# A change to a kernel

A Trainium2 kernel in Tile. Each change is traced through the code before it is run; then its result is given, and at the end why.

## The inputs

From the reference program:

~~~python
D_MODEL = 1024
BATCH = 1
SEQ = 512
DEPTH = 2
GRID_W = 64
CTX_LEN = 256
N_MIXERS = 2
N_HEADS = 8
KV_HEADS = 2
GROUP = N_HEADS // KV_HEADS
HEAD_DIM = D_MODEL // N_HEADS
Q_DIM = N_HEADS * HEAD_DIM
KV_DIM = KV_HEADS * HEAD_DIM
AXIS_DIM = HEAD_DIM // 2
AXIS_PAIRS = AXIS_DIM // 2
ROPE_THETA = 10000.0
Q_BLOCK = 128
ATTN_SCALE = 1.0 / math.sqrt(HEAD_DIM)
POOL_WINDOWS = (2, 4, 8, 16)
POOL_GROUPS = len(POOL_WINDOWS)
POOL_CH = D_MODEL // POOL_GROUPS
D_FF = 2816
CONV_W = 3
N_MOD = 6
EPS = 1e-6
kernel_name = "hybrid_attn_pool_convffn_diffusion_trunk"
_drawn_inputs = setup_inputs
def setup_inputs(seed: int = 0) -> dict:
    key = jax.random.key(seed)
    ks = jax.random.split(key, 32)
    f32 = jnp.float32
    n_attn = (DEPTH + N_MIXERS - 1) // N_MIXERS
    n_pool = DEPTH // N_MIXERS
    nrm = lambda k, shape, s: jax.random.normal(k, shape, f32) * s
    gain = lambda k, shape: 1.0 + 0.05 * jax.random.normal(k, shape, f32)
    return {
        "x": nrm(ks[0], (BATCH, SEQ, D_MODEL), 1.0),
        "c": nrm(ks[1], (BATCH, D_MODEL), 1.0),
        "ctx": nrm(ks[2], (BATCH, CTX_LEN, D_MODEL), 1.0),
        "c_ctx": nrm(ks[3], (D_MODEL,), 1.0),
        "w_mod": nrm(ks[4], (DEPTH, D_MODEL, N_MOD * D_MODEL), 0.5 * D_MODEL ** -0.5),
        "b_mod": nrm(ks[5], (DEPTH, N_MOD * D_MODEL), 0.02),
        "g_pre_mix": gain(ks[6], (DEPTH, D_MODEL)),
        "g_post_mix": gain(ks[7], (DEPTH, D_MODEL)),
        "g_pre_ffn": gain(ks[8], (DEPTH, D_MODEL)),
        "g_post_ffn": gain(ks[9], (DEPTH, D_MODEL)),
        "w_qkv": nrm(ks[10], (n_attn, D_MODEL, Q_DIM + 2 * KV_DIM), D_MODEL ** -0.5),
        "g_q": gain(ks[11], (n_attn, HEAD_DIM)),
        "g_k": gain(ks[12], (n_attn, HEAD_DIM)),
        "w_o": nrm(ks[13], (n_attn, Q_DIM, D_MODEL), Q_DIM ** -0.5),
        "w_pool": nrm(ks[14], (n_pool, POOL_GROUPS, POOL_CH, POOL_CH), POOL_CH ** -0.5),
        "b_pool": nrm(ks[15], (n_pool, POOL_GROUPS, POOL_CH), 0.02),
        "pool_scale": gain(ks[16], (n_pool, D_MODEL)),
        "w_up": nrm(ks[17], (DEPTH, D_MODEL, 2 * D_FF), D_MODEL ** -0.5),
        "conv_w": nrm(ks[18], (DEPTH, CONV_W, D_FF), CONV_W ** -0.5),
        "conv_b": nrm(ks[19], (DEPTH, D_FF), 0.02),
        "w_down": nrm(ks[20], (DEPTH, D_FF, D_MODEL), D_FF ** -0.5),
    }
def setup_inputs(seed=0):
    import zlib
    import numpy as np
    out = dict(_drawn_inputs(seed))
    spreads = {}
    factors = {'g_pre_mix': 3.556,
     'g_post_mix': 2.795,
     'g_post_ffn': 2.804,
     'g_q': 8.0,
     'g_k': 8.0,
     'b_pool': 8.0,
     'pool_scale': 4.211,
     'conv_b': 8.0}
    for name, (base, spread) in spreads.items():
        noise = np.random.default_rng([zlib.crc32(name.encode()), seed]).standard_normal(out[name].shape)
        drawn = base * np.exp(spread * noise) if base else spread * noise
        out[name] = __import__('jax').numpy.asarray(drawn.astype(out[name].dtype))
    for name, factor in factors.items():
        out[name] = (out[name] * factor).astype(out[name].dtype)
    return out
~~~

## The kernel

This version passes the check below.

~~~python
import math
from contextlib import ExitStack
import numpy as np
import concourse.bass as bass
import concourse.tile as tile
from concourse import mybir
from concourse._compat import with_exitstack
from concourse.masks import make_identity
F32 = mybir.dt.float32
F32R = mybir.dt.float32r
AF = mybir.ActivationFunctionType
ALU = mybir.AluOpType
AX = mybir.AxisListType
P = 128
D = 1024
SEQ = 512
CTX = 256
KT = D // P
TT = SEQ // P
CT = CTX // P
H = 8
KV = 2
GRP = H // KV
HD = 128
NK = SEQ + CTX
NKT = NK // P
DFF = 2816
FT = DFF // P
GRID_W = 64
THETA = 10000.0
EPS = 1e-6
SCALE = 1.0 / math.sqrt(HD)
WINDOWS = (2, 4, 8, 16)
HALO = 8
BW = 3 * P + 2 * HALO
NSLOT = 64
@with_exitstack
def trunk(ctx: ExitStack, tc: tile.TileContext, a, out: bass.AP):
    nc = tc.nc
    V, S, G, T = nc.vector, nc.scalar, nc.gpsimd, nc.tensor
    const = ctx.enter_context(tc.tile_pool(name="const", bufs=1))
    wp = ctx.enter_context(tc.tile_pool(name="wp", bufs=5))
    work = ctx.enter_context(tc.tile_pool(name="work", bufs=4))
    small = ctx.enter_context(tc.tile_pool(name="small", bufs=4))
    dram = ctx.enter_context(tc.tile_pool(name="dram", bufs=2, space=bass.MemoryType.DRAM))
    def psum_pool(name):
        return tc.tile_pool(name=name, bufs=1, space=bass.MemoryType.PSUM, reuse_waits="tile")
    banks = ExitStack()
    psum = banks.enter_context(psum_pool("psum0"))
    bank_ = [psum.tile([P, 512], F32, name=f"b{i}") for i in range(8)]
    def bank(i):
        return bank_[i]
    base = nc.bump_sbuf(NSLOT * 2048)[0]
    def place(name, i, shape, dt=F32R):
        return nc.alloc_sbuf_tensor_at(name, [P, *shape], dt, offset=base + int(i * 2048)).ap()
    def slots(name, i, n, dt=F32R):
        return place(name, i, (n, 512), dt)
    def flat(z):
        return z.rearrange("p a b -> p (a b)")
    def rows(name, i, n=2, dt=F32):
        return flat(slots(name, i, n, dt))
    def F(z):
        return z.bitcast(F32)
    ident = const.tile([P, P], F32, name="ident")
    make_identity(nc, ident)
    mhalf = const.tile([P, 8], F32, name="mhalf")
    G.memset(mhalf, -0.5)
    ones = const.tile([33, P], F32R, name="ones")
    one32 = slots("one32", 16, 1, F32)[:33, 0, :P]
    V.memset(one32, 1.0)
    V.tensor_copy(ones, one32)
    gcols = const.tile([P, 4, 2, KT], F32, name="gcols")
    bmod = const.tile([P, 2, 6, KT], F32, name="bmod")
    convc = const.tile([P, 2, FT, 4], F32, name="convc")
    mods = const.tile([P, 2, 6, KT], F32, name="mods")
    cmods = const.tile([P, 2, KT], F32, name="cmods")
    Acol = const.tile([P, 2, 2, KT], F32, name="Acol")
    Acx = const.tile([P, KT], F32, name="Acx")
    Gcol = const.tile([P, 2, 2, KT], F32, name="Gcol")
    scrow = rows("scrow", 60)
    Grow = const.tile([P, D], F32, name="Grow")
    cvt = slots("cvt", 62, 2, F32)
    h32 = const.tile([P, KT, P], F32, name="h32")
    x = [const.tile([P, D], F32, name=f"x{t}") for t in range(TT)]
    def mm3(ps, lhs, rhs, first, last):
        (lh, ll), (rh, rl) = lhs, rhs
        T.matmul(ps, lh, rh, start=first, stop=False)
        T.matmul(ps, lh, rl, start=False, stop=False)
        T.matmul(ps, ll, rh, start=False, stop=last)
    def split(hi, lo, src):
        S.copy(hi, src)
        V.tensor_sub(lo, src, F(hi))
    def load_raw(src):
        raw = wp.tile([P, 1024], F32, tag="raw", name="raw", bufs=2)
        nc.sync.dma_start(out=raw, in_=src)
        return raw
    def load_w(src, n, dst=None):
        raw = load_raw(src)
        if dst is None:
            hi = wp.tile([P, 1024], F32R, tag="whi", name="whi")
            lo = wp.tile([P, 1024], F32R, tag="wlo", name="wlo")
        else:
            hi, lo = dst
        split(hi, lo, raw)
        return tuple(z.rearrange("p (a b) -> p a b", a=n) for z in (hi, lo))
    def row_tile(name):
        return work.tile([P, D], F32, tag="row", name=name)
    def power(v, n):
        r = small.tile([P, 4], F32, tag="rr", name="rr")
        G.tensor_tensor(r[:, :n], v, mhalf[:, :n], op=ALU.pow)
        return r[:, :n]
    def rstd(ss, n, dim):
        v = small.tile([P, 4], F32, tag="rv", name="rv")
        V.tensor_scalar(v[:, :n], ss, 1.0 / dim, EPS, op0=ALU.mult, op1=ALU.add)
        return power(v[:, :n], n)
    def rstd_halves(src, junk):
        ss = small.tile([P, 2], F32, tag="ss2", name="ss2")
        v = small.tile([P, 2], F32, tag="rv2", name="rv2")
        for c in range(2):
            S.activation(junk[:, c * 512:(c + 1) * 512], src[:, c * 512:(c + 1) * 512], AF.Square,
                         accum_out=ss[:, c:c + 1])
        V.tensor_scalar(v[:, 0:1], ss[:, 0:1], 1.0 / D, EPS, op0=ALU.mult, op1=ALU.add)
        V.tensor_scalar(v[:, 1:2], ss[:, 1:2], 1.0 / D, v[:, 0:1], op0=ALU.mult, op1=ALU.add)
        return power(v[:, 1:2], 1)
    def rstd_row(src, junk):
        ss = small.tile([P, 1], F32, tag="ss", name="ss")
        S.activation(junk, src, AF.Square, accum_out=ss)
        return rstd(ss, 1, D)
    mjunk = rows("mjunk", 50)
    def mod_chunk(i, v, j, ctxrow=None):
        raw = load_raw(a["w_mod"][i, v, j])
        bias = bmod[:, i, v, j:j + 1]
        if ctxrow is not None:
            V.tensor_tensor_reduce(mjunk, raw, ctxrow, 1.0, bias, ALU.mult, ALU.add, cmods[:, v, j:j + 1])
        V.tensor_tensor_reduce(raw, raw, scrow, 1.0, bias, ALU.mult, ALU.add, mods[:, i, v, j:j + 1])
    def mod_vector(i, v, then=None):
        def last():
            mod_chunk(i, v, KT - 1)
            if then is not None:
                then()
        return [lambda j=j: mod_chunk(i, v, j) for j in range(KT - 1)] + [last]
    def gain_col(i, n):
        V.scalar_tensor_tensor(Acol[:, i, n, :], mods[:, i, 3 * n + 1, :], 1.0, gcols[:, n, i, :],
                               op0=ALU.add, op1=ALU.mult)
    def gate_col(i, n):
        V.tensor_mul(Gcol[:, i, n, :], mods[:, i, 3 * n + 2, :], gcols[:, 2 + n, i, :])
    def to_row(dst, col):
        d = dram.tile([KT, P], F32, tag="bounce", name="bounce")
        nc.sync.dma_start(out=d.rearrange("j p -> p j"), in_=col)
        nc.sync.dma_start(out=dst, in_=d.rearrange("j p -> (j p)").unsqueeze(0).broadcast_to([P, D]))
    bg = []
    def background(n):
        for _ in range(min(n, len(bg))):
            bg.pop(0)()
    hT = slots("hT", 0, 2 * KT)
    def h_ops(sl):
        return [(hT[:, k, sl], hT[:, KT + k, sl]) for k in range(KT)]
    def pre_norm(t, pair, xn, A, Bc):
        r = rstd_row(x[t], xn)
        V.tensor_scalar(xn, x[t], r, None, op0=ALU.mult)
        ps = pair.rearrange("p c (j s) -> p (c j) s", s=P)
        for j in range(KT):
            T.transpose(ps[:, j, :], xn[:, j * P:(j + 1) * P], ident)
        sl = slice(t * P, (t + 1) * P)
        for j in range(KT):
            if j < 4:
                V.tensor_scalar(h32[:, j, :], ps[:, j, :], A[:, j:j + 1], Bc[:, j:j + 1], op0=ALU.mult, op1=ALU.add)
            else:
                S.activation(h32[:, j, :], ps[:, j, :], AF.Identity, bias=Bc[:, j:j + 1], scale=A[:, j:j + 1])
        split(hT[:, :KT, sl], hT[:, KT:, sl], h32)
    def post_norm(y, junk, Gt, t):
        r = rstd_halves(y, junk)
        V.scalar_tensor_tensor(y, y, r, Gt, op0=ALU.mult, op1=ALU.mult)
        V.tensor_add(x[t], x[t], y)
    def out_proj(tiles, order, lhs, src, nk, done, each, last=4):
        nb = nk // 2
        def block(t, c, kk, w):
            for k2 in range(2):
                k = 2 * kk + k2
                mm3(B2[t][:, c, :], lhs(k, t), (w[0][:, k2, :], w[1][:, k2, :]), k == 0, k == nk - 1)
        tail = []
        for c in range(2):
            for kk in range(nb):
                w = load_w(src(c, kk), 2)
                if c == 1 and kk >= nb - last:
                    tail.append((kk, w))
                else:
                    for t in (order if c == 0 and kk == 0 else tiles):
                        block(t, c, kk, w)
                each(c, kk)
        for t in tiles:
            for kk, w in tail:
                block(t, 1, kk, w)
            done(t)
    crow = row_tile("crow")
    nc.sync.dma_start(out=crow, in_=a["c"][0].broadcast_to([P, D]))
    S.activation(scrow, crow, AF.Silu)
    nc.sync.dma_start(out=bmod, in_=a["b_mod"])
    nc.sync.dma_start(out=gcols, in_=a["gcols"])
    cscrow = rows("cscrow", 48)
    mraws = [rows(f"mraw{n}", 54 + 2 * n) for n in range(3)]
    first = [(v, j) for j in range(KT) for v in range(2)]
    def first_load():
        n = len(KT * [0]) * 2 - len(first)
        v, j = first.pop(0)
        raw = mraws[n % 3]
        nc.sync.dma_start(out=raw, in_=a["w_mod"][0, v, j])
        bias = bmod[:, 0, v, j:j + 1]
        V.tensor_tensor_reduce(mjunk, raw, cscrow, 1.0, bias, ALU.mult, ALU.add, cmods[:, v, j:j + 1])
        V.tensor_tensor_reduce(raw, raw, scrow, 1.0, bias, ALU.mult, ALU.add, mods[:, 0, v, j:j + 1])
    ccrow = row_tile("ccrow")
    nc.sync.dma_start(out=ccrow, in_=a["c"][1].broadcast_to([P, D]))
    S.activation(cscrow, ccrow, AF.Silu)
    first_load()
    xnT = []
    for n in range(CT + TT):
        xn = rows(f"xn{n}", 16 + 2 * n)
        if n < CT:
            src = row_tile("cx")
            nc.sync.dma_start(out=src, in_=a["ctx"][n * P:(n + 1) * P, :])
        else:
            src = x[n - CT]
            nc.sync.dma_start(out=src, in_=a["x"][(n - CT) * P:(n - CT + 1) * P, :])
        r = rstd_row(src, xn)
        S.activation(xn, src, AF.Copy, scale=r)
        xnT.append(xn)
        if n % 2 == 1:
            first_load()
    cTs = [(slots(f"cT{n}", 44 + 2 * n, 2), slots(f"c32{n}", 52 + n, 1, F32)[:, 0, :CTX]) for n in range(2)]
    hh32 = h32.rearrange("p (n a) b -> p n (a b)", n=2)
    wkv = []
    for j in range(KT):
        while first and first[0][1] <= j:
            first_load()
        js = slice(j, j + 1)
        V.scalar_tensor_tensor(Acol[:, 0, 0, js], mods[:, 0, 1, js], 1.0, gcols[:, 0, 0, js], op0=ALU.add, op1=ALU.mult)
        V.scalar_tensor_tensor(Acx[:, js], cmods[:, 1, js], 1.0, gcols[:, 0, 0, js], op0=ALU.add, op1=ALU.mult)
        if j % 2 == 0:
            i = 28 + 2 * j
            wkv.append(load_w(a["w_qkv"][2, j // 2], 2, (rows(f"wkvh{j}", i, dt=F32R), rows(f"wkvl{j}", i + 2, dt=F32R))))
        f = slice(j * P, (j + 1) * P)
        for n in range(CT + TT):
            tp = bank(7)[:, n * P:(n + 1) * P] if n < CT else bank(6)[:, (n - CT) * P:(n - CT + 1) * P]
            T.transpose(tp, xnT[n][:, f], ident)
        cT, c32 = cTs[j % 2]
        h1 = hh32[:, j % 2, :]
        S.activation(h1, bank(6), AF.Identity, bias=mods[:, 0, 0, js], scale=Acol[:, 0, 0, js])
        S.activation(c32, bank(7)[:, :CTX], AF.Identity, bias=cmods[:, 0, js], scale=Acx[:, js])
        split(hT[:, j, :], hT[:, KT + j, :], h1)
        split(cT[:, 0, :CTX], cT[:, 1, :CTX], c32)
        w = (wkv[j // 2][0][:, j % 2, :], wkv[j // 2][1][:, j % 2, :])
        for n in range(CT + TT):
            if n < CT:
                lhs = [cT[:, z, n * P:(n + 1) * P] for z in range(2)]
            else:
                lhs = h_ops(slice((n - CT) * P, (n - CT + 1) * P))[j]
            mm3(bank(n), lhs, w, j == 0, j == KT - 1)
    rope = slots("rope", 44, 2, F32).rearrange("p c (t d) -> p c t d", d=HD)
    gqk = row_tile("gqk")
    ropeg = [slots(f"ropeg{n}", 56 + 2 * n, 2, F32).rearrange("p c (t d) -> p c t d", d=HD) for n in range(2)]
    def fold_rope():
        nc.sync.dma_start(out=rope, in_=a["rope"])
        nc.sync.dma_start(out=gqk[:, :HD], in_=a["g_q"].broadcast_to([P, HD]))
        nc.sync.dma_start(out=gqk[:, HD:2 * HD], in_=a["g_k"].broadcast_to([P, HD]))
        nc.sync.dma_start(out=convc, in_=a["conv"])
        for n in (1, 0):
            gv = gqk[:, n * HD:(n + 1) * HD]
            V.tensor_mul(ropeg[n][:, 0], rope[:, 0], gv.unsqueeze(1).broadcast_to([P, TT, HD]))
            for ax in range(2):
                for hf in range(2):
                    d0, d1 = ax * 64 + hf * 32, ax * 64 + (1 - hf) * 32
                    V.tensor_mul(ropeg[n][:, 1, :, d0:d0 + 32], rope[:, 1, :, d0:d0 + 32],
                                 gv[:, d1:d1 + 32].unsqueeze(1).broadcast_to([P, TT, 32]))
    def rotate(src, n, t, nh, t1, t2):
        cos, sin = ropeg[n][:, 0, t], ropeg[n][:, 1, t]
        V.tensor_mul(t1.rearrange("p (h d) -> p h d", d=HD), src.rearrange("p (h d) -> p h d", d=HD),
                     cos.unsqueeze(1).broadcast_to([P, nh, HD]))
        s4 = src.rearrange("p (y f d) -> p y f d", f=2, d=32)
        o4 = t2.rearrange("p (y f d) -> p y f d", f=2, d=32)
        r4 = sin.rearrange("p (x f d) -> p x f d", f=2, d=32)
        for hf in range(2):
            V.tensor_mul(o4[:, :, hf, :].rearrange("p (h x) d -> p h x d", x=2),
                         s4[:, :, 1 - hf, :].rearrange("p (h x) d -> p h x d", x=2),
                         r4[:, :, hf, :].unsqueeze(1).broadcast_to([P, nh, 2, 32]))
        V.tensor_add(t1, t1, t2)
    kvg = [place(f"kv{g}", 16 + 6 * g, (4, NK)) for g in range(KV)]
    kT = [[kvg[g][:, z, :] for z in range(2)] for g in range(KV)]
    vT = [[kvg[g][:, 2 + z, :].rearrange("p (n d) -> p n d", d=HD) for z in range(2)] for g in range(KV)]
    def do_kv(n):
        ps = bank(n)
        k = ps[:, :KV * HD]
        ssk = small.tile([P, 4], F32, tag="ssk", name="ssk")
        row = row_tile("kn")
        t1, t2, kn = (row[:, i * 256:(i + 1) * 256] for i in range(3))
        for h in range(KV):
            S.activation(kn[:, h * HD:(h + 1) * HD], k[:, h * HD:(h + 1) * HD], AF.Square, accum_out=ssk[:, h:h + 1])
        r = rstd(ssk[:, :KV], KV, HD)
        vi = TT + n if n < CT else n - CT
        for g in range(KV):
            split(vT[g][0][:, vi, :], vT[g][1][:, vi, :], ps[:, (KV + g) * HD:(KV + g + 1) * HD])
        if n < CT:
            for h in range(KV):
                V.scalar_tensor_tensor(kn[:, h * HD:(h + 1) * HD], k[:, h * HD:(h + 1) * HD], r[:, h:h + 1],
                                       gqk[:, HD:2 * HD], op0=ALU.mult, op1=ALU.mult)
        else:
            rotate(k, 1, n - CT, KV, t1, t2)
            for h in range(KV):
                S.activation(kn[:, h * HD:(h + 1) * HD], t1[:, h * HD:(h + 1) * HD], AF.Copy, scale=r[:, h:h + 1])
        for g in range(KV):
            T.transpose(ps[:, g * P:(g + 1) * P], kn[:, g * HD:(g + 1) * HD], ident)
        for g in range(KV):
            split(kT[g][0][:, vi * P:(vi + 1) * P], kT[g][1][:, vi * P:(vi + 1) * P], ps[:, g * P:(g + 1) * P])
    qT = [[slots(f"qT{c}{z}", 28 + 8 * c + 4 * z, 4) for z in range(2)] for c in range(KV)]
    pT = [[place(f"pT{n}{z}", 44 + 6 * n + 3 * z, (NKT, 256)) for z in range(2)] for n in range(2)]
    def q_mm(c, t, ps, ws, ks):
        for k in ks:
            hi, lo = ws[k // 2]
            mm3(ps, h_ops(slice(t * P, (t + 1) * P))[k], (hi[:, k % 2, :], lo[:, k % 2, :]), k == 0, k == KT - 1)
    def q_done(c, t, ps):
        ssq = small.tile([P, 4], F32, tag="ssq", name="ssq")
        row = row_tile("qr")
        t1, t2 = row[:, :512], row[:, 512:]
        for h in range(4):
            S.activation(t2[:, h * HD:(h + 1) * HD], ps[:, h * HD:(h + 1) * HD], AF.Square, accum_out=ssq[:, h:h + 1])
        r = rstd(ssq, 4, HD)
        rs = small.tile([P, 4], F32, tag="rs", name="rs")
        V.tensor_scalar(rs, r, SCALE, None, op0=ALU.mult)
        rotate(ps, 0, t, 4, t1, t2)
        for h in range(4):
            S.activation(t1[:, h * HD:(h + 1) * HD], t1[:, h * HD:(h + 1) * HD], AF.Copy, scale=rs[:, h:h + 1])
        for h in range(4):
            T.transpose(ps[:, h * P:(h + 1) * P], t1[:, h * HD:(h + 1) * HD], ident)
        hi, lo = (z[:, :, t * P:(t + 1) * P] for z in qT[c])
        split(hi, lo, ps.rearrange("p (h s) -> p h s", h=4))
    fold_rope()
    wq = [load_w(a["w_qkv"][0, kk], 2) for kk in range(4)]
    qbank = [6, 7, 6, 7]
    for t in range(TT):
        q_mm(0, t, bank(qbank[t]), wq, range(KT))
        if t == 0:
            for n in range(CT + TT):
                do_kv(n)
        q_done(0, t, bank(qbank[t]))
    bg += mod_vector(0, 2, lambda: (gate_col(0, 0), to_row(Grow, Gcol[:, 0, 0, :])))
    bg += mod_vector(0, 3) + mod_vector(0, 4, lambda: gain_col(0, 1))
    banks.close()
    psum = banks.enter_context(psum_pool("psum1"))
    sc_ps = [psum.tile([P, 1024], F32, name=f"sc{i}") for i in range(2)]
    tp_ps = [psum.tile([P, 512], F32, name=f"tp{i}") for i in range(2)]
    inner = ExitStack()
    psum = inner.enter_context(psum_pool("psum1q"))
    q1_ps = [psum.tile([P, 512], F32, name=f"q1{i}") for i in range(2)]
    heads = [(g, t, hh) for g in range(KV) for t in range(TT) for hh in range(GRP)]
    p_of = {}
    tp_n = [0]
    def tp_next():
        tp_n[0] += 1
        return tp_ps[tp_n[0] % 2]
    def scores(i):
        g, t, hh = heads[i]
        ps = sc_ps[i % 2]
        ql = tuple(z[:, hh, t * P:(t + 1) * P] for z in qT[g])
        for sl in (slice(0, SEQ), slice(SEQ, NK)):
            mm3(ps[:, sl], ql, [z[:, sl] for z in kT[g]], True, True)
        nm = small.tile([P, 1], F32, tag="nm", name="nm")
        V.tensor_reduce(nm, ps[:, :NK], axis=AX.X, op=ALU.max, negate=True)
        p = row_tile("p")[:, :NK]
        sm = small.tile([P, 1], F32, tag="sm", name="sm")
        S.activation(p, ps[:, :NK], AF.Exp, bias=nm, accum_out=sm)
        ri = small.tile([P, 1], F32, tag="ri", name="ri")
        V.reciprocal(ri, sm)
        S.activation(p, p, AF.Copy, scale=ri)
        p_of[i] = p
    def values(i):
        g, t, hh = heads[i]
        p = p_of.pop(i)
        pt = pT[hh // 2]
        for n in range(2):
            tp = tp_next()[:, :3 * P]
            for kt in range(3):
                T.transpose(tp[:, kt * P:(kt + 1) * P], p[:, (3 * n + kt) * P:(3 * n + kt + 1) * P], ident)
            hi, lo = (z[:, 3 * n:3 * n + 3, (hh % 2) * P:(hh % 2 + 1) * P] for z in pt)
            split(hi, lo, tp.rearrange("p (k s) -> p k s", k=3))
        if hh % 2 == 0:
            return
        po = tp_next()[:, :256]
        for kt in range(NKT):
            mm3(po, [z[:, kt, :] for z in vT[g]], [z[:, kt, :] for z in pt], kt == 0, kt == NKT - 1)
        hi, lo = (z[:, hh - 1:hh + 1, t * P:(t + 1) * P] for z in qT[g])
        split(hi, lo, po.rearrange("p (h s) -> p h s", h=2))
    wo_dst = [None] * 5 + [(rows("wo5h", 56, dt=F32R), rows("wo5l", 58, dt=F32R)),
                           (rows("wo6h", 16, dt=F32R), rows("wo6l", 18, dt=F32R)),
                           (rows("wo7h", 20, dt=F32R), rows("wo7l", 62, dt=F32R))]
    wo, fill = [], []
    def wo_block(t, n):
        c, kk = n // 4, n % 4
        hi, lo = wo[n]
        for k2 in range(2):
            k = 2 * kk + k2
            lhs = [z[:, k % 4, t * P:(t + 1) * P] for z in qT[k // 4]]
            mm3(y_ps[:, c, :], lhs, (hi[:, k2, :], lo[:, k2, :]), k == 0, k == KT - 1)
        if n == 7:
            row = row_tile("mixrow")
            post_norm(flat(y_ps), row, Grow, t)
            pre_norm(t, y_ps, row, Acol[:, 0, 1], mods[:, 0, 3])
    DEPTH = 2
    for i in range(len(heads) + DEPTH):
        if i == len(heads) // 2 + DEPTH:
            inner.close()
            psum = inner.enter_context(psum_pool("psum1y"))
            y_ps = psum.tile([P, 2, 512], F32, name="y")
        if i < len(heads):
            scores(i)
            g, t, hh = heads[i]
            if g == 0:
                if i == 0:
                    wq = [load_w(a["w_qkv"][1, kk], 2) for kk in range(4)]
                q_mm(1, t, q1_ps[t % 2], wq, range(2 * hh, 2 * hh + 2))
                if hh == GRP - 1:
                    q_done(1, t, q1_ps[t % 2])
                background(1 + i % 2)
            elif len(wo) < 8:
                for _ in range(2):
                    n = len(wo)
                    wo.append(load_w(a["w_o"][n // 4, n % 4], 2, wo_dst[n]))
            for _ in range(min(2, len(fill))):
                fill.pop(0)()
        if i >= DEPTH:
            values(i - DEPTH)
            g, t, hh = heads[i - DEPTH]
            if g == 1 and hh == GRP - 1:
                fill += [lambda t=t, n=n: wo_block(t, n) for n in range(8)]
    for f in fill:
        f()
    inner.close()
    banks.close()
    psum = banks.enter_context(psum_pool("psum2"))
    B2 = [psum.tile([P, 2, 512], F32, name=f"y{i}") for i in range(4)]
    def up(i, put, per_pair, early=2):
        def mm(ps, w, sl):
            hs = h_ops(sl)
            for n in range(2):
                for k in range(KT):
                    mm3(ps[:, n, sl], (w[n][0][:, k, :], w[n][1][:, k, :]), hs[k], k == 0, k == KT - 1)
        def act(f):
            ps = B2[f % 4]
            gate, val = ps[:, 0, :], ps[:, 1, :]
            cc = convc[:, i, f, :]
            cv = cvt[:, f % 2, :]
            S.activation(cv, gate, AF.Identity, bias=cc[:, 3:4], scale=cc[:, 1:2])
            V.scalar_tensor_tensor(cv[:, 1:], gate[:, :SEQ - 1], cc[:, 0:1], cv[:, 1:], op0=ALU.mult, op1=ALU.add)
            V.scalar_tensor_tensor(cv[:, :SEQ - 1], gate[:, 1:], cc[:, 2:3], cv[:, :SEQ - 1],
                                   op0=ALU.mult, op1=ALU.add)
            S.activation(cv, cv, AF.Silu)
            V.tensor_mul(cv, val, cv)
            put(f, cv)
        load = lambda f: [load_w(a["w_up"][i, f, n], KT) for n in range(2)]
        ws = [load(f) for f in range(early)]
        for half in range(2):
            for f in range(early):
                mm(B2[f], ws[f], slice(half * 256, (half + 1) * 256))
                if half:
                    act(f)
        for f in range(early, FT):
            mm(B2[f % 4], load(f), slice(0, SEQ))
            act(f)
            per_pair(f)
    a0 = [place(f"a0_{n}", i, (m, FT, 2, P)) for n, (i, m) in enumerate(((16, 1), (27, 2), (49, 1)))]
    a0_of = ((0, 0), (1, 0), (1, 1), (2, 0))
    def put0(f, cv):
        o = 0
        for z in a0:
            m = z.shape[1]
            split(z[:, :, f, 0, :], z[:, :, f, 1, :], cv[:, o:o + m * P].rearrange("p (m s) -> p m s", m=m))
            o += m * P
    def lhs0(k, t):
        n, m = a0_of[t]
        return a0[n][:, m, k, 0, :], a0[n][:, m, k, 1, :]
    bg += mod_vector(0, 5, lambda: (gate_col(0, 1), to_row(Grow, Gcol[:, 0, 1, :])))
    bg += mod_vector(1, 0) + mod_vector(1, 1, lambda: gain_col(1, 0))
    bg += mod_vector(1, 2, lambda: gate_col(1, 0))
    bg += mod_vector(1, 3) + mod_vector(1, 4, lambda: gain_col(1, 1))
    bg += mod_vector(1, 5, lambda: gate_col(1, 1))
    up(0, put0, lambda f: background(2))
    Gm1 = flat(cvt)
    hTp = [[slots(f"hTp{n}{z}", 28 + 4 * n + 2 * z, 2) for z in range(2)] for n in range(2)]
    wpl_dst = [[rows(f"wpl{n}{z}", i + 2 * z, dt=F32R) for z in range(2)] for n, i in enumerate((41, 45))]
    Arow, Brow = rows("Arow", 23), rows("Brow", 25)
    bandt = rows("band", 19, 4)[:, :4 * BW].rearrange("p (g b) -> p g b", g=4)
    bp = rows("bp", 60, dt=F32R)
    wpl, hx = [], []
    def pool_bias():
        ps, b = row_tile("psr"), row_tile("bpr")
        nc.sync.dma_start(out=ps, in_=a["pool_scale"].broadcast_to([P, D]))
        V.memset(b[0:33, :], 0.0)
        nc.sync.dma_start(out=b[0:1, :], in_=a["b_pool"])
        nc.sync.dma_start(out=b[32:33, :], in_=a["b_pool"])
        V.tensor_mul(b[0:33, :], b[0:33, :], ps[0:33, :])
        S.copy(bp[0:33, :], b[0:33, :])
        V.tensor_sub(bp[32:33, :], b[32:33, :], F(bp[32:33, :]))
        return ps
    def pool_weights(ps):
        for kk in range(2):
            raw = load_raw(a["w_pool"][kk])
            V.tensor_mul(raw, raw, ps)
            hi, lo = wpl_dst[kk]
            split(hi, lo, raw)
            wpl.append(tuple(z.rearrange("p (g e) -> p g e", g=4) for z in (hi, lo)))
    def mix(t):
        ps = B2[t].rearrange("p c (j s) -> p (c j) s", s=P)
        var = 0 if t == 0 else 2 if t == TT - 1 else 1
        for j in range(KT):
            g = j // 2
            f = slice(j * P, (j + 1) * P)
            parts = [(hx[t], slice(var * P, (var + 1) * P), slice(0, P))]
            if t > 0:
                parts.append((hx[t - 1], slice(3 * P, 3 * P + HALO), slice(0, HALO)))
            if t < TT - 1:
                parts.append((hx[t + 1], slice(3 * P + HALO, BW), slice(P - HALO, P)))
            for n, (h, bs, os) in enumerate(parts):
                T.matmul(ps[:, j, os], h[:, f], bandt[:, g, bs], start=n == 0, stop=n == len(parts) - 1)
        hi, lo = (z.rearrange("p a (j s) -> p (a j) s", s=P) for z in hTp[t % 2])
        split(hi, lo, ps)
        for g in range(4):
            y = B2[t][:, g // 2, (g % 2) * 256:(g % 2 + 1) * 256]
            for k in range(2):
                j = 2 * g + k
                mm3(y, (hi[:, j, :], lo[:, j, :]), (wpl[k][0][:, g, :], wpl[k][1][:, g, :]), k == 0, False)
            T.matmul(y, ones, bp[0:33, g * 256:(g + 1) * 256], start=False, stop=True)
        row = row_tile("mixrow")
        post_norm(flat(B2[t]), row, Gm1, t)
        pre_norm(t, B2[t], row, Acol[:, 1, 1], mods[:, 1, 3])
    hx_at = (36, 38)
    def after_ffn0(t):
        h = rows(f"hx{t}", hx_at[t]) if t < 2 else row_tile("hx")
        post_norm(flat(B2[t]), h, Grow, t)
        r = rstd_row(x[t], h)
        V.scalar_tensor_tensor(h, x[t], r, Arow, op0=ALU.mult, op1=ALU.mult)
        V.tensor_add(h, h, Brow)
        hx.append(h)
        if t > 0:
            mix(t - 1)
        if t == TT - 1:
            mix(t)
    ps_row = []
    def each0(c, kk):
        background(1)
        if c == 1 and kk == 0:
            background(100)
            to_row(Gm1, Gcol[:, 1, 0, :])
            ps_row.append(pool_bias())
    def done0(t):
        if t == 0:
            to_row(Arow, Acol[:, 1, 0, :])
            to_row(Brow, mods[:, 1, 0, :])
            nc.sync.dma_start(out=bandt, in_=a["band"])
        if t == 2:
            pool_weights(ps_row[0])
        todo.append(t)
    todo = []
    def each1(c, kk):
        n = 11 * c + kk
        if n in (0, 4, 8):
            after_ffn0(todo.pop(0))
    w_down0 = lambda c, kk: a["w_down"][0, c, kk]
    out_proj((0, 1, 2), (2, 0, 1), lhs0, w_down0, FT, done0, each0)
    out_proj((3,), (3,), lhs0, w_down0, FT, after_ffn0, each1, last=0)
    a1 = [slots(f"a1_{f}", 16 + 2 * f, 2) for f in range(FT)]
    up(1, lambda f, cv: split(a1[f][:, 0, :], a1[f][:, 1, :], cv), lambda f: None)
    to_row(Grow, Gcol[:, 1, 1, :])
    def finish(t):
        row = row_tile("outrow")
        post_norm(flat(B2[t]), row, Grow, t)
        nc.sync.dma_start(out=out[t * P:(t + 1) * P, :], in_=x[t])
    out_proj(range(TT), (2, 3, 0, 1), lambda k, t: [a1[k][:, z, t * P:(t + 1) * P] for z in range(2)],
             lambda c, kk: a["w_down"][1, c, kk], FT, finish, lambda c, kk: None)
    banks.close()
def _constants():
    f = np.float32
    rows = SEQ // GRID_W
    pairs = HD // 4
    r = np.repeat(np.arange(rows, dtype=f), GRID_W)
    c = np.tile(np.arange(GRID_W, dtype=f), rows)
    iv = (f(THETA) ** (-np.arange(pairs, dtype=f) / f(pairs))).astype(f)
    ang = np.stack([r[:, None] * iv, c[:, None] * iv], axis=1).astype(f)
    cos, sin = np.cos(ang), np.sin(ang)
    C = np.stack([cos, cos], axis=2).reshape(TT, P, HD)
    Sn = np.stack([-sin, sin], axis=2).reshape(TT, P, HD)
    rope = np.ascontiguousarray(np.stack([C, Sn]).transpose(2, 0, 1, 3)).astype(f)
    t = np.arange(SEQ)
    band = np.zeros((P, 4, BW), f)
    for g, w in enumerate(WINDOWS):
        lo, hi = np.clip(t - w // 2, 0, SEQ), np.clip(t + (w - w // 2), 0, SEQ)
        m = ((t[:, None] >= lo) & (t[:, None] < hi)).astype(f) * (f(1.0) / (hi - lo).astype(f))
        e = m - np.eye(SEQ, dtype=f)
        for v, k in enumerate((0, 1, TT - 1)):
            band[:, g, v * P:(v + 1) * P] = e[k * P:(k + 1) * P, k * P:(k + 1) * P]
        band[:, g, 3 * P:3 * P + HALO] = e[0:P, P:P + HALO]
        band[:, g, 3 * P + HALO:] = e[2 * P:3 * P, 2 * P - HALO:2 * P]
    return rope, band
def _layout(x, c, ctx, c_ctx, w_mod, b_mod, g_pre_mix, g_post_mix, g_pre_ffn, g_post_ffn,
            w_qkv, g_q, g_k, w_o, w_pool, b_pool, pool_scale, w_up, conv_w, conv_b, w_down):
    n = np.ascontiguousarray
    col = lambda v: v.reshape(*v.shape[:-1], KT, P)
    rope, band = _constants()
    m = {
        "x": x.reshape(SEQ, D),
        "ctx": ctx.reshape(CTX, D),
        "c": np.stack([c.reshape(1, D), c_ctx.reshape(1, D)]),
        "gcols": col(np.stack([g_pre_mix, g_pre_ffn, g_post_mix, g_post_ffn])).transpose(3, 0, 1, 2),
        "w_mod": w_mod.reshape(2, D, 6, KT, P).transpose(0, 2, 3, 4, 1),
        "b_mod": b_mod.reshape(2, 6, KT, P).transpose(3, 0, 1, 2),
        "g_q": g_q.reshape(1, HD),
        "g_k": g_k.reshape(1, HD),
        "w_qkv": w_qkv.reshape(4, 2, P, 3, 512).transpose(3, 0, 2, 1, 4).reshape(3, 4, P, 1024),
        "w_o": w_o.reshape(4, 2, P, 2, 512).transpose(3, 0, 2, 1, 4).reshape(2, 4, P, 1024),
        "w_pool": w_pool.reshape(4, 2, P, 256).transpose(1, 2, 0, 3).reshape(2, P, 1024),
        "b_pool": b_pool.reshape(1, D),
        "pool_scale": pool_scale.reshape(1, D),
        "w_up": w_up.reshape(2, KT, P, 2, FT, P).transpose(0, 4, 3, 2, 1, 5).reshape(2, FT, 2, P, KT * P),
        "conv": np.concatenate([conv_w, conv_b[:, None, :]], axis=1).reshape(2, 4, FT, P).transpose(3, 0, 2, 1),
        "w_down": w_down.reshape(2, FT // 2, 2, P, 2, 512).transpose(0, 4, 1, 3, 2, 5).reshape(2, 2, FT // 2, P, 1024),
        "rope": rope,
        "band": band,
    }
    return {k: n(v) for k, v in m.items()}
def kernel(**inputs):
    import concourse.bacc as bacc
    from concourse.bass_utils import run_bass_kernel_spmd
    nc = bacc.Bacc("TRN2", target_bir_lowering=False, num_devices=1, dynamic_dma_scratch_size=1024)
    arrays, aps = {}, {}
    for name, v in _layout(**{k: np.asarray(v) for k, v in inputs.items()}).items():
        arrays[f"in_{name}"] = v
        aps[name] = nc.dram_tensor(f"in_{name}", v.shape, mybir.dt.from_np(v.dtype), kind="ExternalInput").ap()
    out = nc.dram_tensor("out_x", (SEQ, D), F32, kind="ExternalOutput").ap()
    with tile.TileContext(nc) as tc:
        trunk(tc, aps, out)
    r = run_bass_kernel_spmd(nc, [arrays], core_ids=[0])
    return r.results[0]["out_x"].reshape(1, SEQ, D)
~~~

## The check

Each version is built for the chip and then run in the instruction-level simulator with its race detector on. The run must end, and the outputs must be finite and agree with the reference within bounds. A version can fail by a data race, a semaphore race, a deadlock, NaN or inf, wrong values, a read of memory that it has not written, or a refusal by the build. The simulator fills memory that was never written with NaN and refuses most reads of bytes that still belong to an earlier tile. Tile gives a tile its slot at its first write; tiles of one tag take their slots in the order in which the code first writes them, while other ready work may be reordered; a deadlock over slots is found when the kernel is built. The race detector takes semaphore waits and drains, with what follows from them, as order. Queue order serves between TensorE's matmuls and transposes, except in the row-tile case below; on another engine it does not order a compute instruction's write after an earlier compute instruction's read, whatever the distance. It also counts as data races, when nothing orders them, two engines on one PSUM bank and 32-partition quadrant, reads included; two matmuls from different row tiles of one tiling mode into one bank and quadrant; and two Pool instructions in which different Q7 cores both read or both write the same 16 partitions, the cores being counted from each operand's start partition. A wait on an engine's compute instruction covers its earlier compute instructions. Most reads of SBUF or PSUM bytes last written under another tensor's name are refused, padding included.

## Change 1, to the kernel above

~~~diff
--- before.py
+++ after.py
@@ -113,12 +113,12 @@
         v = small.tile([P, 4], F32, tag="rv", name="rv")
         V.tensor_scalar(v[:, :n], ss, 1.0 / dim, EPS, op0=ALU.mult, op1=ALU.add)
         return power(v[:, :n], n)
-    def rstd_halves(src, junk):
+    HALVES = (slice(0, 512), slice(512, D))
+    def rstd_halves(halves, junk):
         ss = small.tile([P, 2], F32, tag="ss2", name="ss2")
         v = small.tile([P, 2], F32, tag="rv2", name="rv2")
         for c in range(2):
-            S.activation(junk[:, c * 512:(c + 1) * 512], src[:, c * 512:(c + 1) * 512], AF.Square,
-                         accum_out=ss[:, c:c + 1])
+            S.activation(junk[:, HALVES[c]], halves[c], AF.Square, accum_out=ss[:, c:c + 1])
         V.tensor_scalar(v[:, 0:1], ss[:, 0:1], 1.0 / D, EPS, op0=ALU.mult, op1=ALU.add)
         V.tensor_scalar(v[:, 1:2], ss[:, 1:2], 1.0 / D, v[:, 0:1], op0=ALU.mult, op1=ALU.add)
         return power(v[:, 1:2], 1)
@@ -155,29 +155,39 @@
     hT = slots("hT", 0, 2 * KT)
     def h_ops(sl):
         return [(hT[:, k, sl], hT[:, KT + k, sl]) for k in range(KT)]
+    def halves(z):
+        return [z[:, c] for c in HALVES]
     def pre_norm(t, pair, xn, A, Bc):
-        r = rstd_row(x[t], xn)
-        V.tensor_scalar(xn, x[t], r, None, op0=ALU.mult)
-        ps = pair.rearrange("p c (j s) -> p (c j) s", s=P)
-        for j in range(KT):
-            T.transpose(ps[:, j, :], xn[:, j * P:(j + 1) * P], ident)
+        r = rstd_halves(halves(x[t]), xn)
+        ps = [z.rearrange("p (j s) -> p j s", s=P) for z in pair]
         sl = slice(t * P, (t + 1) * P)
-        for j in range(KT):
-            if j < 4:
-                V.tensor_scalar(h32[:, j, :], ps[:, j, :], A[:, j:j + 1], Bc[:, j:j + 1], op0=ALU.mult, op1=ALU.add)
-            else:
-                S.activation(h32[:, j, :], ps[:, j, :], AF.Identity, bias=Bc[:, j:j + 1], scale=A[:, j:j + 1])
-        split(hT[:, :KT, sl], hT[:, KT:, sl], h32)
+        for c in range(2):
+            V.tensor_scalar(xn[:, HALVES[c]], x[t][:, HALVES[c]], r, None, op0=ALU.mult)
+            for j in range(4):
+                f = 4 * c + j
+                T.transpose(ps[c][:, j, :], xn[:, f * P:(f + 1) * P], ident)
+        for c in range(2):
+            for j in range(4):
+                f = 4 * c + j
+                if c == 0:
+                    V.tensor_scalar(h32[:, f, :], ps[c][:, j, :], A[:, f:f + 1], Bc[:, f:f + 1],
+                                    op0=ALU.mult, op1=ALU.add)
+                else:
+                    S.activation(h32[:, f, :], ps[c][:, j, :], AF.Identity, bias=Bc[:, f:f + 1], scale=A[:, f:f + 1])
+        for c in range(2):
+            k = slice(4 * c, 4 * c + 4)
+            split(hT[:, k, sl], hT[:, KT + 4 * c:KT + 4 * c + 4, sl], h32[:, k, :])
     def post_norm(y, junk, Gt, t):
         r = rstd_halves(y, junk)
-        V.scalar_tensor_tensor(y, y, r, Gt, op0=ALU.mult, op1=ALU.mult)
-        V.tensor_add(x[t], x[t], y)
+        for c in range(2):
+            V.scalar_tensor_tensor(y[c], y[c], r, Gt[:, HALVES[c]], op0=ALU.mult, op1=ALU.mult)
+            V.tensor_add(x[t][:, HALVES[c]], x[t][:, HALVES[c]], y[c])
     def out_proj(tiles, order, lhs, src, nk, done, each, last=4):
         nb = nk // 2
         def block(t, c, kk, w):
             for k2 in range(2):
                 k = 2 * kk + k2
-                mm3(B2[t][:, c, :], lhs(k, t), (w[0][:, k2, :], w[1][:, k2, :]), k == 0, k == nk - 1)
+                mm3(B2[t][c], lhs(k, t), (w[0][:, k2, :], w[1][:, k2, :]), k == 0, k == nk - 1)
         tail = []
         for c in range(2):
             for kk in range(nb):
@@ -392,23 +402,23 @@
                            (rows("wo6h", 16, dt=F32R), rows("wo6l", 18, dt=F32R)),
                            (rows("wo7h", 20, dt=F32R), rows("wo7l", 62, dt=F32R))]
     wo, fill = [], []
-    def wo_block(t, n):
+    def wo_block(t, n, y_ps):
         c, kk = n // 4, n % 4
         hi, lo = wo[n]
         for k2 in range(2):
             k = 2 * kk + k2
             lhs = [z[:, k % 4, t * P:(t + 1) * P] for z in qT[k // 4]]
-            mm3(y_ps[:, c, :], lhs, (hi[:, k2, :], lo[:, k2, :]), k == 0, k == KT - 1)
+            mm3(y_ps[c], lhs, (hi[:, k2, :], lo[:, k2, :]), k == 0, k == KT - 1)
         if n == 7:
             row = row_tile("mixrow")
-            post_norm(flat(y_ps), row, Grow, t)
+            post_norm(y_ps, row, Grow, t)
             pre_norm(t, y_ps, row, Acol[:, 0, 1], mods[:, 0, 3])
     DEPTH = 2
     for i in range(len(heads) + DEPTH):
         if i == len(heads) // 2 + DEPTH:
             inner.close()
             psum = inner.enter_context(psum_pool("psum1y"))
-            y_ps = psum.tile([P, 2, 512], F32, name="y")
+            y_ps = [psum.tile([P, 512], F32, name=f"y{c}") for c in range(2)]
         if i < len(heads):
             scores(i)
             g, t, hh = heads[i]
@@ -423,28 +433,28 @@
                 for _ in range(2):
                     n = len(wo)
                     wo.append(load_w(a["w_o"][n // 4, n % 4], 2, wo_dst[n]))
-            for _ in range(min(2, len(fill))):
-                fill.pop(0)()
+        for _ in range(min(2, len(fill))):
+            fill.pop(0)(y_ps)
         if i >= DEPTH:
             values(i - DEPTH)
             g, t, hh = heads[i - DEPTH]
             if g == 1 and hh == GRP - 1:
-                fill += [lambda t=t, n=n: wo_block(t, n) for n in range(8)]
-    for f in fill:
-        f()
+                fill += [lambda y, t=t, n=n: wo_block(t, n, y) for n in range(8)]
     inner.close()
     banks.close()
     psum = banks.enter_context(psum_pool("psum2"))
-    B2 = [psum.tile([P, 2, 512], F32, name=f"y{i}") for i in range(4)]
+    B2 = [[psum.tile([P, 512], F32, name=f"b{i}{c}") for c in range(2)] for i in range(4)]
+    for f in fill:
+        f(B2[2])
     def up(i, put, per_pair, early=2):
         def mm(ps, w, sl):
             hs = h_ops(sl)
             for n in range(2):
                 for k in range(KT):
-                    mm3(ps[:, n, sl], (w[n][0][:, k, :], w[n][1][:, k, :]), hs[k], k == 0, k == KT - 1)
+                    mm3(ps[n][:, sl], (w[n][0][:, k, :], w[n][1][:, k, :]), hs[k], k == 0, k == KT - 1)
         def act(f):
             ps = B2[f % 4]
-            gate, val = ps[:, 0, :], ps[:, 1, :]
+            gate, val = ps
             cc = convc[:, i, f, :]
             cv = cvt[:, f % 2, :]
             S.activation(cv, gate, AF.Identity, bias=cc[:, 3:4], scale=cc[:, 1:2])
@@ -507,36 +517,40 @@
             split(hi, lo, raw)
             wpl.append(tuple(z.rearrange("p (g e) -> p g e", g=4) for z in (hi, lo)))
     def mix(t):
-        ps = B2[t].rearrange("p c (j s) -> p (c j) s", s=P)
+        ps = [z.rearrange("p (j s) -> p j s", s=P) for z in B2[t]]
         var = 0 if t == 0 else 2 if t == TT - 1 else 1
-        for j in range(KT):
-            g = j // 2
-            f = slice(j * P, (j + 1) * P)
-            parts = [(hx[t], slice(var * P, (var + 1) * P), slice(0, P))]
-            if t > 0:
-                parts.append((hx[t - 1], slice(3 * P, 3 * P + HALO), slice(0, HALO)))
-            if t < TT - 1:
-                parts.append((hx[t + 1], slice(3 * P + HALO, BW), slice(P - HALO, P)))
-            for n, (h, bs, os) in enumerate(parts):
-                T.matmul(ps[:, j, os], h[:, f], bandt[:, g, bs], start=n == 0, stop=n == len(parts) - 1)
         hi, lo = (z.rearrange("p a (j s) -> p (a j) s", s=P) for z in hTp[t % 2])
-        split(hi, lo, ps)
+        for c in range(2):
+            for i in range(4):
+                j = 4 * c + i
+                g = j // 2
+                f = slice(j * P, (j + 1) * P)
+                parts = [(hx[t], slice(var * P, (var + 1) * P), slice(0, P))]
+                if t > 0:
+                    parts.append((hx[t - 1], slice(3 * P, 3 * P + HALO), slice(0, HALO)))
+                if t < TT - 1 and g > 0:
+                    parts.append((hx[t + 1], slice(3 * P + HALO, BW), slice(P - HALO, P)))
+                for n, (h, bs, os) in enumerate(parts):
+                    T.matmul(ps[c][:, i, os], h[:, f], bandt[:, g, bs], start=n == 0, stop=n == len(parts) - 1)
+            k = slice(4 * c, 4 * c + 4)
+            split(hi[:, k, :], lo[:, k, :], ps[c])
         for g in range(4):
-            y = B2[t][:, g // 2, (g % 2) * 256:(g % 2 + 1) * 256]
+            y = B2[t][g // 2][:, (g % 2) * 256:(g % 2 + 1) * 256]
             for k in range(2):
                 j = 2 * g + k
                 mm3(y, (hi[:, j, :], lo[:, j, :]), (wpl[k][0][:, g, :], wpl[k][1][:, g, :]), k == 0, False)
             T.matmul(y, ones, bp[0:33, g * 256:(g + 1) * 256], start=False, stop=True)
         row = row_tile("mixrow")
-        post_norm(flat(B2[t]), row, Gm1, t)
+        post_norm(B2[t], row, Gm1, t)
         pre_norm(t, B2[t], row, Acol[:, 1, 1], mods[:, 1, 3])
     hx_at = (36, 38)
     def after_ffn0(t):
         h = rows(f"hx{t}", hx_at[t]) if t < 2 else row_tile("hx")
-        post_norm(flat(B2[t]), h, Grow, t)
-        r = rstd_row(x[t], h)
-        V.scalar_tensor_tensor(h, x[t], r, Arow, op0=ALU.mult, op1=ALU.mult)
-        V.tensor_add(h, h, Brow)
+        post_norm(B2[t], h, Grow, t)
+        r = rstd_halves(halves(x[t]), h)
+        for c in HALVES:
+            V.scalar_tensor_tensor(h[:, c], x[t][:, c], r, Arow[:, c], op0=ALU.mult, op1=ALU.mult)
+            V.tensor_add(h[:, c], h[:, c], Brow[:, c])
         hx.append(h)
         if t > 0:
             mix(t - 1)
@@ -570,7 +584,7 @@
     to_row(Grow, Gcol[:, 1, 1, :])
     def finish(t):
         row = row_tile("outrow")
-        post_norm(flat(B2[t]), row, Grow, t)
+        post_norm(B2[t], row, Grow, t)
         nc.sync.dma_start(out=out[t * P:(t + 1) * P, :], in_=x[t])
     out_proj(range(TT), (2, 3, 0, 1), lambda k, t: [a1[k][:, z, t * P:(t + 1) * P] for z in range(2)],
              lambda c, kk: a["w_down"][1, c, kk], FT, finish, lambda c, kk: None)
~~~

### Trace

1. The hunks in order.
 - `rstd_halves` takes a list of two halves. `HALVES` is new. The tags `ss2` and `rv2` are unchanged.
 - `pre_norm` uses `rstd_halves(halves(x[t]), xn)`, takes `pair` as two one-bank tiles, and works per half on `xn`, `h32` and `hT`.
 - `post_norm` works per half on `y[c]`, `Gt` and `x[t]`. `out_proj` writes `B2[t][c]`.
 - `wo_block` receives `y_ps`. `y_ps` becomes tiles `y0`, `y1`.
 - The `fill` pops leave the `if i < len(heads)` branch. The leftovers run after `banks.close()` into `B2[2]`.
 - `B2` becomes eight `[P, 512]` tiles `b00`..`b31`. `up` indexes them.
 - `mix` goes per half and adds `and g > 0` to the next-tile halo. `after_ffn0` and `finish` follow suit.

2. `rstd_halves`. `S.activation(junk[:, HALVES[c]], halves[c], AF.Square, accum_out=ss[:, c:c + 1])` gives ss0 and ss1. Then v0 = ss0/D + EPS and v1 = ss1/D + v0, which is the mean square plus EPS over all 1024 columns. In `pre_norm` it replaces `rstd_row(x[t], xn)` with the same value up to rounding. The parameter `halves` shadows the later function of that name only inside this body, so `halves[c]` indexes the list. Both calls in `after_ffn0` and `pre_norm` pass `halves(x[t])`, whose entries are `z[:, 0:512]` and `z[:, 512:1024]`.

3. `pre_norm` indices. For c=0, f runs 0..3; for c=1, 4..7. `ps[c][:, j, :]` receives `xn[:, f*P:(f+1)*P]`, so bank c column block j holds feature block f. The reads use `A[:, f:f+1]` and `h32[:, f, :]`, on Vector for c=0 and Scalar for c=1. The splits write `hT[:, 0:4]` with `hT[:, 8:12]`, then `hT[:, 4:8]` with `hT[:, 12:16]`: all 16 planes, with KT = 8. Every plane of `h32` is written before its split.
 Could Vector and Scalar meet in one bank? Vector reads bank 0 of the pair only, Scalar bank 1 only. The transposes of each bank precede its reads through dependencies on that same tile. `xn` is written as junk by Scalar and then by Vector in the same columns; r depends on both Square instructions through `ss`, so the order follows from the data.

4. `post_norm`. `V.scalar_tensor_tensor(y[c], y[c], r, Gt[:, HALVES[c]], ...)` has one PSUM tensor input, and `V.tensor_add(x.., x.., y[c])` has one. The Trainium skill's PSUM page allows a Vector instruction one tensor input from PSUM and fp32 writes there; both hold. The gate row and `x[t]` columns match y's half. The Square reads of `y[c]` finish before r exists, so the in-place write of `y[c]` follows them.

5. Is `y_ps` bound whenever a fill runs? `fill` first grows when `heads[i - 2]` has g=1 and hh=3, index 19, so i=21. `y_ps` is made at i = 32//2 + 2 = 18. Bound.

6. Can one tile's eight blocks be cut between `y_ps` and `B2[2]`? That would lose the partial sum. At the end of i=21, 8 entries (t=0) are added; i=22,23,24,25 pop 2 each, the eighth being n=7. Later in i=25, values(23) adds t=1; i=26..29 pop it; values(27) in i=29 adds t=2; i=30,31,32,33 pop it, the last two only because the pops now sit outside the branch. Then values(31) in i=33 adds t=3. Exactly eight entries remain, all t=3, and `for f in fill: f(B2[2])` runs them whole. No cut.

7. Are the operands of the late t=3 blocks alive? `wo[0..4]` live in `whi`/`wlo` with bufs=5. Eight loads came at i=16..19, and no `load_w` comes between then and the loop `for f in fill`. `ws = [load(f) for f in range(early)]` comes after it in code, and its slots wait on the readers. `wo7l` sits in slot 62, shared with `cvt`; `cvt` is written first in `act(0)`, which consumes `hT` columns 256:512, and those come from t=3's `pre_norm`, after all `wo` reads. `wo6`/`wo7h` in slots 16..21 meet `a0`, also written only through `act`. The `qT` t=3 columns were written by values(31).

8. PSUM space and reuse. At i=18: `sc0`, `sc1` take 4 banks, `tp` 2 and `y0`, `y1` 2, making 8. `psum2` holds 8 one-bank tiles. `b20`/`b21` must wait for whatever earlier tile held their banks, all of whose readers come earlier in the code and need nothing from `psum2`. No cycle arises. `up` with early=2 uses `B2[0]` and `B2[1]` first; f=2 reaches `B2[2]` after t=3's `pre_norm` in code, through dependencies on that tile. The new names `b00`..`b31` differ from `b0`..`b7`, and the pool of those is closed.

9. `row` slots at i=32,33, where pops are new. The first-write order is p(30), p(31), `mixrow` (t=2, i=33), then `mixrow` (t=3). With four slots, the first mixrow replaces p(28) or older, consumed by values(28) at i=30. The second replaces p(29), consumed at i=31. No wait turns back on itself.

10. `up`. `ps[n][:, sl]` puts gate in tile 0 and value in tile 1, and `gate, val = ps` unpacks in that order. For the early pairs, half 1 starts a new group in a bank whose half-0 group is finished. By the skill's PSUM page a first matmul clears bits and not data, so half 0 stays.

11. `mix`: does `if t < TT - 1 and g > 0` drop needed terms? For g=0, w=2: `lo` = t-1 and `hi` = t + (2 - 1) = t+1, so an output at s uses sources s-1 and s. The band's rows are sources and columns are outputs, from `t[:, None] >= lo`. The block `e[2 * P:3 * P, 2 * P - HALO:2 * P]` has sources 256..383 and outputs 248..255; the largest `hi` is 256 and the condition is source < hi, so the mask is 0. The identity is also off-diagonal there. The dropped product is exactly zero. For g=1, w=4, `hi` = t+2 and the part is kept. The previous-tile part (source 127, output 128) is nonzero and kept for all g.
 With t=0, g=0, `parts` has length 1, so the one matmul has both start and stop. Correct.

12. `mix`, the rest. j = 4c+i covers 0..7. The split writes `hi[:, 4c:4c+4, :]` from bank c. Each group j ends before j+1 starts in the same bank. Projection g uses bank g//2, columns (g%2)*256, and planes 2g, 2g+1, both from bank g//2's split. Its start over those columns waits for the Scalar and Vector reads of that tile. The lower `tensor_sub` needs Scalar's `hi`, so the two readers of a bank are ordered. While bank 1 is written, bank 0 may be read: different banks do not collide.

13. `after_ffn0`. `h[:, c]` is junk, then the product, then the sum with `Brow[:, c]`, the same engine and order as the data demands. Both halves are filled before `hx.append(h)`. `mix(t-1)` finds `hx[t]`. `B2[3]` accumulates during mixes 0 and 1 in its own two banks.

14. Weighing. The two places with most risk are the halo guard, closed by `hi` = t + (w - w // 2) giving t+1 for w=2, and the hand-over of leftovers to `B2[2]`, closed by the count that leaves exactly t=3's eight blocks. No access lacks a writer, no PSUM total grows, and no operand breaks an engine rule. The forecast is a pass.

Verdict before the run: it passes the check (chance of passing: 92 in 100).

### Result

The version passed the check.

## Why change 1 passed

A near version read memory that it had not written, or went out of bounds:

~~~text
RuntimeError: Attempt to read data for psum tensor y2_2551 (id: 18) accessed memory that's potentially conflicting with
  - b4_76 (line 50, id: 5)
  - tp0_903 (line 349, id: 11)
~~~

From that version to this one (the hunks that bear on the fault; 8 others are left out):

~~~diff
--- before.py
+++ after.py
@@ -399,8 +409,8 @@
             k = 2 * kk + k2
             lhs = [z[:, k % 4, t * P:(t + 1) * P] for z in qT[k // 4]]
-            mm3(y_ps[:, c, :], lhs, (hi[:, k2, :], lo[:, k2, :]), k == 0, k == KT - 1)
+            mm3(y_ps[c], lhs, (hi[:, k2, :], lo[:, k2, :]), k == 0, k == KT - 1)
         if n == 7:
             row = row_tile("mixrow")
-            post_norm(flat(y_ps), row, Grow, t)
+            post_norm(y_ps, row, Grow, t)
             pre_norm(t, y_ps, row, Acol[:, 0, 1], mods[:, 0, 3])
     DEPTH = 2
@@ -424,6 +434,6 @@
                     n = len(wo)
                     wo.append(load_w(a["w_o"][n // 4, n % 4], 2, wo_dst[n]))
-            for _ in range(min(2, len(fill))):
-                fill.pop(0)(y_ps)
+        for _ in range(min(2, len(fill))):
+            fill.pop(0)(y_ps)
         if i >= DEPTH:
             values(i - DEPTH)
@@ -434,5 +444,5 @@
     banks.close()
     psum = banks.enter_context(psum_pool("psum2"))
-    B2 = [psum.tile([P, 2, 512], F32, name=f"y{i}") for i in range(4)]
+    B2 = [[psum.tile([P, 512], F32, name=f"b{i}{c}") for c in range(2)] for i in range(4)]
     for f in fill:
         f(B2[2])
~~~

The change's weak point is handing unfinished `wo_block` work from `y_ps` to `B2[2]`. Blocks n = 0..3 (c = 0) fill the first half, n = 4..7 the second, and n = 7 then reads both. A tile's eight blocks must all go to one destination.

The line that keeps this right is `for _ in range(min(2, len(fill))):`, now outside `if i < len(heads)`. Tile t=2's eight blocks join `fill` in trip 29, and trips 30 to 33 pop two each into `y_ps`. Tile 3's blocks join at the end of trip 33, after that trip's pops, so `f(B2[2])` runs exactly those eight.

In the near version the pops sit inside the branch and stop at trip 31. Four blocks of t=2 (n = 0..3) went to `y_ps`, and n = 4..7 ran on `B2[2]`, there named `y2`, writing only its second half. `post_norm` then read the first half. By space, `sc0` and `sc1` fill banks 0 to 3, so `tp0` takes bank 4, the place of `b4` and of the first half of `y2`. The message names exactly those two. The read is likely the Square of the first half; the message gives no instruction.

The rule, from the check, is that most reads of bytes last written under another tensor's name are refused.

On a chip. No chip run of this version is shown, and a pass in the simulator leaves that open.

The trace in hindsight. The forecast was right. Step 6 decided it: its count leaves exactly t=3's eight blocks, and it names the cut that the near version suffers.

Step 7 is false in "those come from t=3's `pre_norm`": columns 256:384 come from t=2's, 384:512 from t=3's. Its "The `qT` t=3 columns were written by values(31)" is also false: values(13), (15) and (29) write the other head pairs.

Step 9 leaves out t=1's mixrow, and its count settles neither "the first mixrow replaces p(28) or older" nor "The second replaces p(29)". The order is p(29), t=1's mixrow, p(30), p(31), t=2's mixrow, t=3's.

The pass settles that the build found no deadlock there.

Step 13 is false in "the same engine": Scalar's Squares write the junk into `h`, and Vector writes the product and the sum. The order still holds, since the product needs `r`, which needs both Squares.

To carry over. When queued partial-sum work is drained partly into one PSUM tile and the rest into another, count the pops per trip and check that the switch falls between whole sets of blocks, both halves included, so that every half that is later read was written under that tile's name.
